# A change to a kernel

A Trainium2 kernel in Tile for eight cores. Each change is traced through the code before it is run; then its result is given, and at the end why.

## The inputs

From the reference program:

~~~python
D_MODEL = 2048
BATCH = 1
SEQ = 512
DEPTH = 1
EXPAND = 2
D_MIX = EXPAND * D_MODEL
W_CONV = D_MIX // 2
W_ATTN = D_MIX - W_CONV
HEAD_DIM = 128
N_HEADS = W_ATTN // HEAD_DIM
CONV_WIDTH = 31
Q_BLOCK = 128
LN_EPS = 1e-5
DN_ALPHA = (2.0 * DEPTH) ** 0.25
DN_BETA = (8.0 * DEPTH) ** -0.25
SPLIT_SIZES = (
    W_CONV,
    W_CONV,
    W_CONV,
    W_ATTN,
    W_ATTN,
    W_ATTN,
    N_HEADS,
    W_ATTN,
)
D_IN = sum(SPLIT_SIZES)
kernel_name = "hybrid_conformer_conv_fox_attn_deepnorm"
_drawn_inputs = setup_float32
def setup_float32(seed: int = 0) -> dict:
    key = jax.random.key(0)
    ks = jax.random.split(key, 12)
    x = jax.random.normal(ks[0], (BATCH, SEQ, D_MODEL), jnp.float32)
    w_in = jax.random.normal(ks[1], (D_MODEL, D_IN), jnp.float32) * D_MODEL ** -0.5
    b_small = 0.02 * jax.random.normal(ks[2], (D_IN,), jnp.float32)
    b_forget = 2.0 + 2.0 * jax.random.uniform(ks[3], (N_HEADS,), jnp.float32)
    f_off = sum(SPLIT_SIZES[:6])
    b_in = b_small.at[f_off:f_off + N_HEADS].set(b_forget)
    w_dw = jax.random.normal(ks[4], (CONV_WIDTH, W_CONV), jnp.float32) * CONV_WIDTH ** -0.5
    b_dw = 0.02 * jax.random.normal(ks[5], (W_CONV,), jnp.float32)
    g_conv_norm = 1.0 + 0.05 * jax.random.normal(ks[6], (W_CONV,), jnp.float32)
    b_conv_norm = 0.02 * jax.random.normal(ks[7], (W_CONV,), jnp.float32)
    w_out = jax.random.normal(ks[8], (D_MIX, D_MODEL), jnp.float32) * (D_MIX ** -0.5) * DN_BETA
    b_out = 0.02 * jax.random.normal(ks[9], (D_MODEL,), jnp.float32)
    g_post = 1.0 + 0.05 * jax.random.normal(ks[10], (D_MODEL,), jnp.float32)
    b_post = 0.02 * jax.random.normal(ks[11], (D_MODEL,), jnp.float32)
    return {"x": x, "w_in": w_in, "b_in": b_in, "w_dw": w_dw, "b_dw": b_dw,
            "g_conv_norm": g_conv_norm, "b_conv_norm": b_conv_norm,
            "w_out": w_out, "b_out": b_out, "g_post": g_post, "b_post": b_post}
def setup_float32(seed=0):
    import zlib
    import numpy as np
    out = dict(_drawn_inputs(seed))
    spreads = {}
    factors = {'b_dw': 8.0, 'g_conv_norm': 7.41, 'b_conv_norm': 28.145, 'b_out': 3.336, 'b_post': 2.912}
    for name, (base, spread) in spreads.items():
        noise = np.random.default_rng([zlib.crc32(name.encode()), seed]).standard_normal(out[name].shape)
        drawn = base * np.exp(spread * noise) if base else spread * noise
        out[name] = __import__('jax').numpy.asarray(drawn.astype(out[name].dtype))
    for name, factor in factors.items():
        out[name] = (out[name] * factor).astype(out[name].dtype)
    return out
def setup_inputs():
    return {k: jnp.asarray(v).astype(jnp.bfloat16) for k, v in setup_float32(0).items()}
~~~

## The kernel

This version passes the check below. Lines that stand in the diff are not repeated here, as marked.

~~~python
import math
import concourse.bass as bass
from concourse.libnrt import PhysicalAddress, get_dma_mask_from_physical, logical_to_physical_core_id
from concourse import mybir
F32 = mybir.dt.float32
BF16 = mybir.dt.bfloat16
ALU = mybir.AluOpType
ACTF = mybir.ActivationFunctionType
AX = mybir.AxisListType
ENG = mybir.EngineType
GROUPS = [list(range(8))]
ALL = ("core_a", "core_b", "hbm")
D = 2048
S = 512
EPS = 1e-5
ALPHA = 2.0 ** 0.25
SCALE = 1.0 / math.sqrt(128.0)
def input_shard_spec():
    return {
        "w_dw": (None, ALL),
        "b_dw": (ALL,),
        "g_conv_norm": (ALL,),
# ... lines 23 to 30 stand in the diff
    x, w_in, b_in = ins["x"], ins["w_in"], ins["b_in"]
    w_dw, w_out = ins["w_dw"], ins["w_out"]
    out = outs[0]
    x2 = x[0]
    with (
        tc.sbuf_pool(name="big", bufs=1) as big,
        tc.sbuf_pool(name="work", bufs=2) as work,
        tc.tile_pool(name="dram", bufs=1, space=bass.MemoryType.DRAM) as dpool,
        tc.psum_pool(name="ps", bufs=1) as ps,
    ):
        ident = big.tile([128, 128], BF16, name="ident")
# ... lines 42 to 49 stand in the diff
                                pattern=[[-1, 128]], channel_multiplier=1)
        tri = big.tile([128, 128], F32, name="tri")
        nc.gpsimd.memset(tri[:], 1.0)
        nc.gpsimd.affine_select(out=tri[:], in_=tri[:], compare_op=ALU.is_ge, fill=0.0, base=0,
# ... lines 54 to 61 stand in the diff
        nc.gpsimd.memset(inv8[:], 1.0 / D)
        sel_conv = big.tile([31, 4, 8], BF16, name="sel_conv")
# ... lines 64 to 78 stand in the diff
        pidp = nc.gpsimd.partition_id()
        xnt = big.tile([128, 4, D], BF16, name="xnt", tag="A")
# ... lines 81 to 95 stand in the diff
                nc.sync.dma_start(out=t[:, :, 256:258], in_=w3[:, :, bass.ds(pid * 2 + 12288, 2)])
        rows = big.tile([16, 256], BF16, name="rows")
        wd_sb = big.tile([31, 256], BF16, name="wd_sb")
        bvf = big.tile([128, 258], BF16, name="bvf")
        bsec = b_in[0:12288].rearrange("(s c) -> s c", c=2048)
        nc.gpsimd.dma_start(out=rows[0:6, :], in_=bsec[:, bass.ds(pidp * 256, 256)])
        nc.gpsimd.dma_start(out=rows[6:7, :], in_=b_in[bass.ds(pidp * 256 + 12304, 256)].unsqueeze(0))
# ... lines 103 to 112 stand in the diff
        nc.sync.dma_start(out=bvf[:, 0:256], in_=b_in[bass.ds(pid * 256 + 10240, 256)].partition_broadcast(128))
        nc.sync.dma_start(out=bvf[:, 256:258], in_=b_in[bass.ds(pid * 2 + 12288, 2)].partition_broadcast(128))
        load_w("q")
        load_w("k")
        load_w("ga")
        load_w("gc")
        wo = big.tile([128, 32, 256], BF16, name="wo")
# ... lines 120 to 128 stand in the diff
        sched.__enter__()
# ... lines 130 to 137 stand in the diff
                    kk = kg * 8 + j
                    nc.tensor.transpose(pt[:, j, :], xn[st][:, kk * 128:(kk + 1) * 128], ident[:])
# ... lines 140 to 168 stand in the diff
                if kk == 0:
                    box.append(mm_tile())
                p = box[0]
                nc.tensor.matmul(p[:], lhsT=W[name][:, kk, ct * 128:(ct + 1) * 128], rhs=xT[:, kk, :],
                                 start=kk == 0, stop=kk == 15)
                if kk == 15:
                    done(p)
            return [lambda kk=kk: step(kk) for kk in range(16)]
        def run(steps):
            for f in steps:
                f()
# ... lines 180 to 191 stand in the diff
                nc.scalar.activation(vb[:], pv[:], ACTF.Identity, bias=colv[:, ct, 0:1], scale=1.0)
# ... lines 193 to 200 stand in the diff
        vS = big.tile([128, 4, 256], BF16, name="vS")
        fl = big.tile([128, 2, 4], F32, name="fl")
        for st in range(4):
            p = mm_tile()
            for kk in range(16):
                nc.tensor.matmul(p[:, 0:258], lhsT=xT[:, kk, st * 128:(st + 1) * 128], rhs=W["v"][:, kk, :],
                                 start=kk == 0, stop=kk == 15)
            nc.vector.tensor_tensor(vS[:, st, :], p[:, 0:256], bvf[:, 0:256], ALU.add)
            nc.vector.tensor_tensor(fl[:, :, st], p[:, 256:258], bvf[:, 256:258], ALU.add)
        fa = big.tile([128, 8], F32, name="fa")
        fl2 = fl[:].rearrange("p h t -> p (h t)")
        nc.vector.scalar_tensor_tensor(fa[:], fl2, -1.0, fl2, ALU.mult, ALU.max)
        nc.scalar.activation(fa[:], fa[:], ACTF.Exp, scale=-1.0)
        nc.scalar.activation(fa[:], fa[:], ACTF.Ln, bias=1.0)
        lf = big.tile([128, 2, 4], F32, name="lf")
        nc.vector.scalar_tensor_tensor(lf[:].rearrange("p h t -> p (h t)"), fl2, 0.0, fa[:], ALU.min, ALU.subtract)
        lpre = big.tile([128, 2, 4], F32, name="lpre")
        nc.vector.memset(lpre[:], 0.0)
        for t in range(1, 4):
            nc.vector.tensor_tensor(lpre[:, :, t], lpre[:, :, t - 1], lf[:, :, t - 1], ALU.add)
        qT = big.tile([128, 2, S], BF16, name="qT")
        kT = big.tile([128, 2, S], BF16, name="kT")
        def q_done(h):
            return lambda p: nc.vector.tensor_scalar(qT[:, h, :], p[:], colv[:, h, 3:4], SCALE, ALU.add, ALU.mult)
        def k_done(h):
            return lambda p: nc.scalar.activation(kT[:, h, :], p[:], ACTF.Identity, bias=colv[:, h, 4:5], scale=1.0)
        run(proj_steps("q", 0, q_done(0)))
        pcum = ps.tile([8, 128], F32, name="pcum", tag="sm", bufs=1)
        nc.tensor.matmul(pcum[:], lhsT=lf[:].rearrange("p h t -> p (h t)"), rhs=tri[:], start=True, stop=False)
# ... lines 230 to 247 stand in the diff
        for ct in range(2):
            p = mm_tile()
            for b in range(8):
                for g4 in range(4):
                    g = ct * 4 + g4
                    nc.tensor.matmul(p[32 * g4:32 * g4 + 32, :], lhsT=wst[:, g * 8 + b, :],
                                     rhs=u4[:, g, 28 - 4 * b:28 - 4 * b + S], start=b == 0, stop=b == 7,
                                     tile_position=(0, 32 * g4))
# ... lines 256 to 261 stand in the diff
                t = work.tile([128, S], F32, name="tg")
                nc.scalar.activation(t[:], p[:], ACTF.Tanh, bias=hcol[:, ct, bi:bi + 1], scale=0.5)
                zb = work.tile([128, S], F32, name="vb")
                nc.scalar.activation(zb[:], p[:], ACTF.Identity, bias=colv[:, ct, bi:bi + 1], scale=1.0)
                g = big.tile([128, S], F32, name=f"g_{name}{ct}")
                nc.vector.scalar_tensor_tensor(g[:], t[:], 1.0, zb[:], ALU.add, ALU.mult)
                G[name, ct] = g
                if (name, ct) in after:
                    after[name, ct]()
            return f
        after = {}
        srow = big.tile([1, 2, 2, S], BF16, name="srow")
        srecv = big.tile([8, 2, 2, S], BF16, name="srecv")
        y = {}
        yg = {}
        yga = big.tile([128, 2, 8, S], BF16, name="yga", tag="A")
        ygc = big.tile([128, 2, 8, S], BF16, name="ygc")
        for i, nm in enumerate(("a0", "a1", "c0", "c1")):
            y[nm] = big.tile([128, S], BF16, name="y_" + nm)
            yg[nm] = (yga, ygc)[i // 2][:, i % 2]
        cctx = tc.collective(replica_groups=GROUPS, shared_outs=[srecv[:], yga[:], ygc[:]], sems=5, stream="y")
        cc = cctx.__enter__()
        def send_y(nm):
            sem = cc.sems[1 + list(yg).index(nm)]
# ... lines 286 to 293 stand in the diff
        def fl_(n):
            for _ in range(n):
                if fill:
                    fill.pop(0)()
        def conv_stats(i):
            src = (cb, cq)[i]
            p = ps.tile([128, S], F32, name="pS", tag="S", bufs=2)
            for ct in range(2):
                nc.tensor.matmul(p[0:1, :], lhsT=onesb[:], rhs=src[:, ct, :], start=ct == 0, stop=ct == 1)
# ... lines 303 to 320 stand in the diff
            nc.scalar.activation(var[:], var[:], ACTF.Exp, scale=-0.5)
            for ct in range(2):
# ... lines 323 to 335 stand in the diff
        st_ = {}
        def att_s(h, qb):
            nk = (qb + 1) * 128
            p = ps.tile([128, S], F32, name="pS", tag="S", bufs=2)
# ... lines 340 to 346 stand in the diff
            rs = work.tile([128, 1], F32, name="rs", bufs=3)
            nc.scalar.activation(pe[:, 0:nk], lg[:, 0:nk], ACTF.Exp, bias=mx[:], scale=1.0, accum_out=rs[:])
            nc.vector.tensor_scalar(rs[:], rs[:], 2.0, None, ALU.mult)
            nc.vector.reciprocal(rs[:], rs[:])
            nc.vector.tensor_scalar(pe[:, 0:nk], pe[:, 0:nk], rs[:], None, ALU.mult)
            st_[h, qb] = pe
        def att_pt(h, qb):
            pe = st_[h, qb]
            pt = ps.tile([128, 8, 128], BF16, name="pt", tag="tr", bufs=2)
            for kb in range(qb + 1):
                nc.tensor.transpose(pt[:, kb, :], pe[:, kb * 128:(kb + 1) * 128], ident[:])
            pts = work.tile([128, 4, 128], BF16, name="pts")
            nc.scalar.copy(pts[:, 0:qb + 1, :], pt[:, 0:qb + 1, :])
            st_[h, qb] = pts
        po = {}
        def att_pv(h, qb):
            nk = (qb + 1) * 128
            if qb == 0:
                po[h] = mm_tile()
            pts = st_[h, qb]
            for kb in range(qb + 1):
                nc.tensor.matmul(po[h][:, qb * 128:nk], lhsT=vS[:, kb, h * 128:(h + 1) * 128], rhs=pts[:, kb, :],
                                 start=kb == 0, stop=kb == qb)
# ... lines 370 to 383 stand in the diff
        att_s(0, 1)
        fl_(4)
        for i in range(2, 10):
            if i < 8:
                att_s(*SEQ[i])
            fl_(3)
            att_pt(*SEQ[i - 2])
# ... lines 391 to 402 stand in the diff
        cctx.__exit__(None, None, None)
        dummy = work.tile([1, 1], F32, name="dummy")
        nc.scalar.activation(dummy[:], y["c1"][0:1, 0:1], ACTF.Square)
# ... lines 406 to 412 stand in the diff
            if first:
                op[st] = mm_tile()
# ... lines 415 to 459 stand in the diff
                pa = PhysicalAddress.from_phys(phys0)
                if rank == 0:
                    total = 0
# ... lines 463 to 475 stand in the diff
                out_part(st, nm, first=i == 0)
# ... lines 477 to 503 stand in the diff
~~~

## The check

Each version is built for the chip and then run in the instruction-level simulator with its race detector on. The run must end, and the outputs must be finite and agree with the reference within bounds. A version can fail by a data race, a semaphore race, a deadlock, NaN or inf, wrong values, a read of memory that it has not written, or a refusal by the build. The simulator fills memory that was never written with NaN and refuses most reads of bytes that still belong to an earlier tile. Tile gives a tile its slot at its first write; tiles of one tag take their slots in the order in which the code first writes them, while other ready work may be reordered; a deadlock over slots is found when the kernel is built. The race detector takes semaphore waits and drains, with what follows from them, as order. Queue order serves between TensorE's matmuls and transposes, except in the row-tile case below; on another engine it does not order a compute instruction's write after an earlier compute instruction's read, whatever the distance. It also counts as data races, when nothing orders them, two engines on one PSUM bank and 32-partition quadrant, reads included; two matmuls from different row tiles of one tiling mode into one bank and quadrant; and two Pool instructions in which different Q7 cores both read or both write the same 16 partitions, the cores being counted from each operand's start partition. A wait on an engine's compute instruction covers its earlier compute instructions. Most reads of SBUF or PSUM bytes last written under another tensor's name are refused, padding included.

## Change 1, to the kernel above

~~~diff
--- before.py
+++ after.py
@@ -23,8 +23,6 @@
         "b_conv_norm": (ALL,),
         "w_out": (None, ALL),
         "b_out": (ALL,),
-        "g_post": (ALL,),
-        "b_post": (ALL,),
     }
 def kernel(tc, ins, outs):
     nc = tc.nc
@@ -42,8 +40,6 @@
         nc.gpsimd.memset(ident[:], 0.0)
         nc.gpsimd.affine_select(out=ident[:], in_=ident[:], compare_op=ALU.not_equal, fill=1.0, base=0,
                                 pattern=[[-1, 128]], channel_multiplier=1)
-        ident32 = big.tile([128, 128], F32, name="ident32")
-        nc.gpsimd.tensor_copy(ident32[:], ident[:])
         negmask = big.tile([128, 128], BF16, name="negmask")
         nc.gpsimd.memset(negmask[:], 0.0)
         nc.gpsimd.affine_select(out=negmask[:], in_=negmask[:], compare_op=ALU.is_ge, fill=-1e30, base=0,
@@ -54,8 +50,6 @@
                                 pattern=[[1, 128]], channel_multiplier=-1)
         ones32 = big.tile([128, 128], F32, name="ones32")
         nc.gpsimd.memset(ones32[:], 1.0)
-        neg1 = big.tile([8, 128], F32, name="neg1")
-        nc.gpsimd.memset(neg1[:], -1.0)
         onesb = big.tile([128, 1], BF16, name="onesb")
         nc.gpsimd.memset(onesb[:], 1.0)
         inv8 = big.tile([8, 128], BF16, name="inv8")
@@ -64,15 +58,6 @@
         nc.gpsimd.memset(sel_conv[:], 0.0)
         nc.gpsimd.affine_select(out=sel_conv[:], in_=sel_conv[:], compare_op=ALU.not_equal, fill=1.0, base=-30,
                                 pattern=[[1, 4], [4, 8]], channel_multiplier=1)
-        bdm = big.tile([8, 2, 4], F32, name="bdm")
-        nc.gpsimd.memset(bdm[:], 0.0)
-        nc.gpsimd.affine_select(out=bdm[:], in_=bdm[:], compare_op=ALU.not_equal, fill=1.0, base=0,
-                                pattern=[[-4, 2], [-1, 4]], channel_multiplier=1)
-        sel16 = big.tile([16, 2], F32, name="sel16")
-        nc.gpsimd.memset(sel16[:], 0.0)
-        for r in range(8):
-            nc.gpsimd.affine_select(out=sel16[:], in_=sel16[:], compare_op=ALU.not_equal, fill=1.0 / D, base=-2 * r,
-                                    pattern=[[-1, 2]], channel_multiplier=1)
         epsb = big.tile([128, 1], F32, name="epsb")
         nc.gpsimd.memset(epsb[:], EPS)
         pid = nc.sync.partition_id()
@@ -81,15 +66,18 @@
         xn = [xnt[:, i, :] for i in range(4)]
         def load_x(i):
             nc.sync.dma_start(out=xn[i], in_=x2[i * 128:(i + 1) * 128, :])
+        wu = big.tile([128, S], BF16, name="wu")
+        nc.vector.memset(wu[:], 0.0)
         OFF = dict(gv=0, gg=2048, gc=4096, q=6144, k=8192, v=10240, ga=12304)
         w3 = w_in[:, :].rearrange("(k p) c -> p k c", p=128)
         W = {}
-        def load_w(name, parts=2):
+        def load_w(name, parts=2, which=None):
             wd = 258 if name == "v" else 256
-            t = big.tile([128, 16, wd], BF16, name="w_" + name, tag="w", bufs=4)
-            W[name] = t
+            if name not in W:
+                W[name] = big.tile([128, 16, wd], BF16, name="w_" + name, tag="w", bufs=4)
+            t = W[name]
             n = 16 // parts
-            for j in range(parts):
+            for j in which or range(parts):
                 nc.sync.dma_start(out=t[:, j * n:(j + 1) * n, 0:256],
                                   in_=w3[:, j * n:(j + 1) * n, bass.ds(pid * 256 + OFF[name], 256)])
             if name == "v":
@@ -103,10 +91,12 @@
         for i, nm in enumerate(("b_dw", "g_conv_norm", "b_conv_norm")):
             nc.gpsimd.dma_start(out=rows[7 + i:8 + i, :], in_=ins[nm][:].unsqueeze(0))
         nc.gpsimd.dma_start(out=wd_sb[:], in_=w_dw[:, :])
-        load_x(0)
-        load_w("gg")
+        for hf in range(2):
+            nc.sync.dma_start(out=xn[0][:, hf * 1024:(hf + 1) * 1024], in_=x2[0:128, hf * 1024:(hf + 1) * 1024])
         load_x(1)
+        load_w("gg", 4, (0, 1))
         load_x(2)
+        load_w("gg", 4, (2, 3))
         load_x(3)
         load_w("gv")
         load_w("v")
@@ -120,9 +110,8 @@
         wo3 = w_out[:, :].rearrange("(k p) c -> p k c", p=128)
         for j in (2, 3, 0, 1):
             nc.sync.dma_start(out=wo[:, j * 8:(j + 1) * 8, :], in_=wo3[:, j * 8:(j + 1) * 8, :])
-        pvec = big.tile([128, 3, 256], BF16, name="pvec")
-        for i, nm in enumerate(("b_out", "g_post", "b_post")):
-            nc.sync.dma_start(out=pvec[:, i, :], in_=ins[nm][:].partition_broadcast(128))
+        pvec = big.tile([128, 256], BF16, name="pvec")
+        nc.sync.dma_start(out=pvec[:], in_=ins["b_out"][:].partition_broadcast(128))
         xr = big.tile([128, 4, 256], BF16, name="xr")
         nc.sync.dma_start(out=xr[:], in_=x2[:, bass.ds(pid * 256, 256)].rearrange("(t p) c -> p t c", p=128))
         sched = tc.manual_schedule(engines={ENG.PE})
@@ -130,8 +119,13 @@
         xT = big.tile([128, 16, S], BF16, name="xT", tag="B")
         def mm_tile():
             return ps.tile([128, S], F32, name="mm", tag="mm", bufs=3)
-        pgg = [mm_tile() for _ in range(2)]
-        for st in range(4):
+        def s_tile():
+            return ps.tile([128, S], F32, name="pS", tag="S", bufs=2)
+        warm = s_tile()
+        for _ in range(6):
+            nc.tensor.matmul(warm[:], lhsT=wu[:, 0:128], rhs=wu[:], start=True, stop=True)
+        pgg = [[mm_tile(), s_tile()] for _ in range(2)]
+        def x_tr(st):
             for kg in range(2):
                 pt = ps.tile([128, 8, 128], BF16, name="pt", tag="tr", bufs=2)
                 for j in range(8):
@@ -140,29 +134,41 @@
                 dst = xT[:, kg * 8:(kg + 1) * 8, st * 128:(st + 1) * 128]
                 nc.vector.tensor_copy(dst[:, 0:4, :], pt[:, 0:4, :])
                 nc.scalar.copy(dst[:, 4:8, :], pt[:, 4:8, :])
-            for ct in range(2):
-                for kk in range(16):
-                    nc.tensor.matmul(pgg[ct][:, st * 128:(st + 1) * 128], lhsT=W["gg"][:, kk, ct * 128:(ct + 1) * 128],
-                                     rhs=xT[:, kk, st * 128:(st + 1) * 128], start=kk == 0, stop=kk == 15)
+        def gg_mm(s0, s1, k0, k1):
+            for kk in range(k0, k1):
+                for ct in range(2):
+                    nc.tensor.matmul(pgg[ct][s0 // 256][:, s0 % 256:s0 % 256 + s1 - s0], lhsT=W["gg"][:, kk, ct * 128:(ct + 1) * 128],
+                                     rhs=xT[:, kk, s0:s1], start=kk == 0, stop=kk == 15)
+        x_tr(0)
+        x_tr(1)
+        gg_mm(0, 256, 0, 8)
+        x_tr(2)
+        gg_mm(256, 384, 0, 8)
+        gg_mm(0, 256, 8, 16)
+        gg_mm(256, 384, 8, 16)
+        x_tr(3)
+        gg_mm(384, 512, 0, 16)
         colv = big.tile([128, 2, 10], F32, name="colv")
         hcol = big.tile([128, 2, 10], F32, name="hcol")
-        for ct in range(2):
-            pc = ps.tile([128, 10], BF16, name="pc", tag="sm", bufs=1)
-            nc.tensor.transpose(pc[:], rows[0:10, ct * 128:(ct + 1) * 128], ident[0:10, 0:10])
-            nc.vector.tensor_copy(colv[:, ct, :], pc[:])
-        nc.vector.tensor_scalar(hcol[:], colv[:], 0.5, None, ALU.mult)
-        w4p = ps.tile([128, 8, 8], F32, name="w4p", tag="sm", bufs=1)
-        for j in range(4):
-            for g in range(8):
-                nc.tensor.matmul(w4p[32 * j:32 * j + 32, g, :], lhsT=wd_sb[:, 32 * g:32 * g + 32],
-                                 rhs=sel_conv[:, j, :], start=True, stop=True, tile_position=(0, 32 * j))
+        def col_vectors():
+            pc = ps.tile([128, 2, 10], BF16, name="pc", tag="sm", bufs=1)
+            for ct in range(2):
+                nc.tensor.transpose(pc[:, ct, :], rows[0:10, ct * 128:(ct + 1) * 128], ident[0:10, 0:10])
+            nc.vector.tensor_copy(colv[:], pc[:])
+            nc.vector.tensor_scalar(hcol[:], colv[:], 0.5, None, ALU.mult)
         w4 = big.tile([128, 64], F32, name="w4")
-        nc.vector.tensor_scalar(w4[:], w4p[:].rearrange("p a b -> p (a b)"), 0.5, None, ALU.mult)
         mask32 = big.tile([128, 32], F32, name="mask32")
-        nc.vector.tensor_reduce(mask32[:], ident[:].rearrange("p (j c) -> p c j", j=4), AX.X, ALU.add)
         wst = big.tile([128, 64, 32], BF16, name="wst")
-        nc.vector.tensor_tensor(wst[:], w4[:].unsqueeze(2).to_broadcast([128, 64, 32]),
-                                mask32[:].unsqueeze(1).to_broadcast([128, 64, 32]), ALU.mult)
+        def dw_weights():
+            w4p = ps.tile([128, 8, 8], F32, name="w4p", tag="sm", bufs=1)
+            for j in range(4):
+                for g in range(8):
+                    nc.tensor.matmul(w4p[32 * j:32 * j + 32, g, :], lhsT=wd_sb[:, 32 * g:32 * g + 32],
+                                     rhs=sel_conv[:, j, :], start=True, stop=True, tile_position=(0, 32 * j))
+            nc.vector.tensor_scalar(w4[:], w4p[:].rearrange("p a b -> p (a b)"), 0.5, None, ALU.mult)
+            nc.vector.tensor_reduce(mask32[:], ident[:].rearrange("p (j c) -> p c j", j=4), AX.X, ALU.add)
+            nc.vector.tensor_tensor(wst[:], w4[:].unsqueeze(2).to_broadcast([128, 64, 32]),
+                                    mask32[:].unsqueeze(1).to_broadcast([128, 64, 32]), ALU.mult)
         def proj_steps(name, ct, done):
             box = []
             def step(kk):
@@ -180,12 +186,15 @@
         u = big.tile([128, 2, 544], BF16, name="u")
         nc.gpsimd.memset(u[:, :, 0:32], 0.0)
         tg = []
-        for ct in range(2):
-            t = work.tile([128, S], F32, name="tg")
-            nc.scalar.activation(t[:], pgg[ct][:], ACTF.Tanh, bias=hcol[:, ct, 1:2], scale=0.5)
-            tg.append(t)
+        def glu_tanh():
+            for ct in range(2):
+                t = work.tile([128, S], F32, name="tg")
+                for hf in range(2):
+                    nc.scalar.activation(t[:, hf * 256:hf * 256 + 256], pgg[ct][hf][:, 0:256], ACTF.Tanh,
+                                         bias=hcol[:, ct, 1:2], scale=0.5)
+                tg.append(t)
         u_d = dpool.tile([256, 544], BF16, name="u_d")
-        u4 = big.tile([128, 8, 540], BF16, name="u4")
+        u4 = big.tile([128, 8, 540], BF16, name="u4", tag="U")
         def glu_done(ct):
             def f(pv):
                 vb = work.tile([128, S], F32, name="vb")
@@ -193,8 +202,13 @@
                 nc.vector.scalar_tensor_tensor(u[:, ct, 32:544], tg[ct][:], 1.0, vb[:], ALU.add, ALU.mult)
                 nc.gpsimd.dma_start(out=u_d[ct * 128:(ct + 1) * 128, :], in_=u[:, ct, :])
             return f
-        for ct in range(2):
-            run(proj_steps("gv", ct, glu_done(ct)))
+        steps = proj_steps("gv", 0, glu_done(0)) + proj_steps("gv", 1, glu_done(1))
+        run(steps[:8])
+        col_vectors()
+        glu_tanh()
+        run(steps[8:24])
+        dw_weights()
+        run(steps[24:])
         for j in range(4):
             nc.gpsimd.dma_start(out=u4[32 * j:32 * j + 32, :, :],
                                 in_=u_d[:, 4 - j:544 - j].rearrange("(g c) s -> c g s", c=32))
@@ -230,18 +244,12 @@
         nc.tensor.matmul(pcum[:], lhsT=lpre[:].rearrange("p h t -> p (h t)"), rhs=ones32[:], start=False, stop=True)
         cumr = big.tile([8, 128], F32, name="cumr")
         nc.vector.tensor_copy(cumr[:], pcum[:])
-        bds = []
-        for h in range(2):
-            bd = work.tile([8, 4, 128], F32, name="bd")
-            nc.vector.tensor_tensor(bd[:], cumr[:].unsqueeze(1).to_broadcast([8, 4, 128]),
-                                    bdm[:, h, :].unsqueeze(2).to_broadcast([8, 4, 128]), ALU.mult)
-            bds.append(bd)
+        cum_d = dpool.tile([8, 128], F32, name="cum_d")
+        nc.sync.dma_start(out=cum_d[:, :], in_=cumr[:])
+        cumb = big.tile([128, 2, S], F32, name="cumb")
+        nc.sync.dma_start(out=cumb[:].rearrange("p h s -> p (h s)"),
+                          in_=cum_d[:, :].rearrange("a b -> (a b)").partition_broadcast(128))
         run(proj_steps("k", 0, k_done(0)))
-        ncb = big.tile([128, 2, S], F32, name="ncb")
-        for h in range(2):
-            pn = ps.tile([128, S], F32, name="pS", tag="S", bufs=2)
-            nc.tensor.matmul(pn[:], lhsT=neg1[:], rhs=bds[h][:].rearrange("p t k -> p (t k)"), start=True, stop=True)
-            nc.scalar.copy(ncb[:, h, :], pn[:])
         c_sb = big.tile([128, 2, S], F32, name="c_sb")
         cb = big.tile([128, 2, S], BF16, name="cb")
         cq = big.tile([128, 2, S], BF16, name="cq")
@@ -256,6 +264,9 @@
             nc.scalar.activation(c_sb[:, ct, :], p[:], ACTF.Identity, bias=colv[:, ct, 7:8], scale=1.0)
             nc.scalar.activation(cq[:, ct, :], p[:], ACTF.Square, bias=colv[:, ct, 7:8], scale=1.0)
             nc.vector.tensor_copy(cb[:, ct, :], c_sb[:, ct, :])
+        gb = big.tile([128, 2, D], BF16, name="gb", tag="U")
+        for i, nm in enumerate(("g_post", "b_post")):
+            nc.sync.dma_start(out=gb[:, i, :], in_=ins[nm][:].partition_broadcast(128))
         G = {}
         def gate_done(name, ct, bi):
             def f(p):
@@ -286,8 +297,6 @@
             inc = cc.remote_dma_broadcast_einops(yg[nm], y[nm][:], remote_sem=sem, repeat="R p s -> S p R s")
             cc.wait_inc(sem, inc, acquire=[yg[nm]])
         fill = []
-        fill += proj_steps("q", 1, q_done(1))
-        fill += proj_steps("k", 1, k_done(1))
         for nm, bi in (("ga", 6), ("gc", 2)):
             for ct in range(2):
                 fill += proj_steps(nm, ct, gate_done(nm, ct, bi))
@@ -303,18 +312,18 @@
             nc.scalar.copy(srow[:, 0, i, :], p[0:1, :])
             nc.vector.tensor_tensor(srow[:, 1, i, :], p[0:1, :], srow[:, 0, i, :], ALU.subtract)
         cn = {}
-        def conv_norm():
-            pm = ps.tile([128, S], F32, name="pS", tag="S", bufs=2)
+        mean = big.tile([128, S], F32, name="mean")
+        msq = big.tile([128, S], F32, name="msq")
+        var = big.tile([128, S], F32, name="var")
+        def conv_norm_a():
+            pm = s_tile()
             for i in range(2):
                 nc.tensor.matmul(pm[:], lhsT=inv8[:], rhs=srecv[:, i, 0, :], start=i == 0, stop=i == 1)
-            pe2 = ps.tile([128, S], F32, name="pS", tag="S", bufs=2)
+            pe2 = s_tile()
             for i in range(2):
                 nc.tensor.matmul(pe2[:], lhsT=inv8[:], rhs=srecv[:, i, 1, :], start=i == 0, stop=i == 1)
-            mean = big.tile([128, S], F32, name="mean")
             nc.scalar.copy(mean[:], pm[:])
-            msq = big.tile([128, S], F32, name="msq")
             nc.scalar.activation(msq[:], pm[:], ACTF.Square)
-            var = big.tile([128, S], F32, name="var")
             nc.vector.tensor_tensor(var[:], pe2[:], msq[:], ALU.subtract)
             nc.vector.tensor_scalar(var[:], var[:], 0.0, EPS, ALU.max, ALU.add)
             nc.scalar.activation(var[:], var[:], ACTF.Ln)
@@ -323,13 +332,15 @@
                 d = c_sb[:, ct, :]
                 nc.gpsimd.tensor_tensor(d, d, mean[:], ALU.subtract)
                 nc.gpsimd.tensor_tensor(d, d, var[:], ALU.mult)
-                t = work.tile([128, S], F32, name="tg")
-                nc.scalar.activation(t[:], d, ACTF.Tanh, bias=hcol[:, ct, 9:10], scale=hcol[:, ct, 8:9])
-                zb = work.tile([128, S], F32, name="vb")
-                nc.scalar.activation(zb[:], d, ACTF.Identity, bias=colv[:, ct, 9:10], scale=colv[:, ct, 8:9])
-                t2 = big.tile([128, S], F32, name=f"cn{ct}")
-                nc.vector.scalar_tensor_tensor(t2[:], t[:], 1.0, zb[:], ALU.add, ALU.mult)
-                cn[ct] = t2
+        def conv_norm_b(ct):
+            d = c_sb[:, ct, :]
+            t = work.tile([128, S], F32, name="tg")
+            nc.scalar.activation(t[:], d, ACTF.Tanh, bias=hcol[:, ct, 9:10], scale=hcol[:, ct, 8:9])
+            zb = work.tile([128, S], F32, name="vb")
+            nc.scalar.activation(zb[:], d, ACTF.Identity, bias=colv[:, ct, 9:10], scale=colv[:, ct, 8:9])
+            t2 = big.tile([128, S], F32, name=f"cn{ct}")
+            nc.vector.scalar_tensor_tensor(t2[:], t[:], 1.0, zb[:], ALU.add, ALU.mult)
+            cn[ct] = t2
         def y_conv(ct):
             nc.vector.scalar_tensor_tensor(y[f"c{ct}"][:], cn[ct][:], 0.25, G["gc", ct][:], ALU.mult, ALU.mult)
             send_y(f"c{ct}")
@@ -340,7 +351,7 @@
             nc.tensor.matmul(p[:, 0:nk], lhsT=qT[:, h, qb * 128:nk], rhs=kT[:, h, 0:nk], start=True, stop=False)
             nc.tensor.matmul(p[:, qb * 128:nk], lhsT=ident[:], rhs=negmask[:], start=False, stop=True)
             lg = work.tile([128, S], F32, name="lg")
-            nc.vector.tensor_tensor(lg[:, 0:nk], p[:, 0:nk], ncb[:, h, 0:nk], ALU.add)
+            nc.vector.tensor_tensor(lg[:, 0:nk], p[:, 0:nk], cumb[:, h, 0:nk], ALU.subtract)
             mx = work.tile([128, 1], F32, name="mx")
             nc.vector.tensor_reduce(mx[:], lg[:, 0:nk], AX.X, ALU.max, negate=True)
             pe = work.tile([128, S], BF16, name="pe", bufs=3)
@@ -370,14 +381,19 @@
         def y_attn(h):
             nc.vector.tensor_tensor(y[f"a{h}"][:], po[h][:], G["ga", h][:], ALU.mult)
             send_y(f"a{h}")
-        fl_(8)
+        q1 = proj_steps("q", 1, q_done(1))
+        run(q1[:8])
         conv_stats(0)
         conv_stats(1)
         inc = cc.remote_dma_broadcast_einops(srecv[:].rearrange("p a b s -> p (a b s)"),
                                              srow[:].rearrange("p a b s -> p (a b s)"),
                                              remote_sem=cc.sems[0], repeat="R p c -> S (R p) c")
         cc.wait_inc(cc.sems[0], inc, acquire=[srecv[:]])
-        fl_(8)
+        run(q1[8:])
+        k1 = proj_steps("k", 1, k_done(1))
+        run(k1[:8])
+        conv_norm_a()
+        run(k1[8:])
         SEQ = [(h, qb) for h in range(2) for qb in range(4)]
         att_s(0, 0)
         fl_(4)
@@ -391,12 +407,10 @@
             fl_(3)
             att_pv(*SEQ[i - 2])
             if i == 5:
-                fl_(1)
                 y_attn(0)
-            if i == 4:
-                conv_norm()
+            if i in (6, 7):
+                conv_norm_b(i - 6)
         y_attn(1)
-        fl_(80 - 73)
         y_conv(0)
         fl_(200)
         y_conv(1)
@@ -406,7 +420,7 @@
         nc.scalar.activation(dummy[:], dummy[:], ACTF.Sqrt)
         tres = big.tile([128, 4, 256], F32, name="tres")
         for st in range(4):
-            nc.vector.scalar_tensor_tensor(tres[:, st, :], xr[:, st, :], ALPHA, pvec[:, 0, :], ALU.mult, ALU.add)
+            nc.vector.scalar_tensor_tensor(tres[:, st, :], xr[:, st, :], ALPHA, pvec[:], ALU.mult, ALU.add)
         KBASE = dict(a0=16, a1=17, c0=0, c1=1)
         op = {}
         def out_part(st, nm, first=False, last=False):
@@ -415,45 +429,18 @@
             for R in range(8):
                 nc.tensor.matmul(op[st][:, 0:256], lhsT=yg[nm][:, R, st * 128:(st + 1) * 128],
                                  rhs=wo[:, KBASE[nm] + 2 * R, :], start=first and R == 0, stop=last and R == 7)
-        strow = big.tile([2, 4, 128], F32, name="strow")
-        strecv = [big.tile([16, 128], F32, name=f"strecv{st}") for st in range(4)]
-        fin = big.tile([128, 4, 7, 256], BF16, name="fin", tag="B")
+        fin = big.tile([128, 4, 8, 130], F32, name="fin", tag="B")
         nc.gpsimd.memset(fin[:], 0.0)
-        o = [big.tile([128, 256], BF16, name=f"o{st}") for st in range(4)]
-        tctx = tc.collective(replica_groups=GROUPS, shared_outs=[t[:] for t in strecv] + [fin[:]], sems=8, stream="t")
+        tctx = tc.collective(replica_groups=GROUPS, shared_outs=[fin[:]], sems=4, stream="t")
         ct_ = tctx.__enter__()
-        rr = {}
+        def rv(st, r):
+            return fin[:, st, r, 0:128].bitcast(BF16)
         def tail_a(st):
-            r = work.tile([128, 256], F32, name="r", bufs=4)
-            stats = work.tile([128, 2], F32, name="stats", bufs=4)
-            nc.vector.scalar_tensor_tensor(r[:], op[st][:, 0:256], 1.0, tres[:, st, :], ALU.mult, ALU.add,
-                                           accum_out=stats[:, 0:1])
+            nc.vector.scalar_tensor_tensor(rv(st, 0), op[st][:, 0:256], 1.0, tres[:, st, :], ALU.mult, ALU.add,
+                                           accum_out=fin[:, st, 0, 128:129])
             sq = work.tile([128, 256], F32, name="sq")
-            nc.scalar.activation(sq[:], r[:], ACTF.Square, accum_out=stats[:, 1:2])
-            rr[st] = (r, stats)
-        def tail_b(st):
-            r, stats = rr[st]
-            pst = ps.tile([2, 128], F32, name="pst", tag="sm", bufs=1)
-            nc.tensor.transpose(pst[:], stats[:], ident32[:])
-            nc.vector.tensor_copy(strow[:, st, :], pst[:])
-            inc = ct_.remote_dma_broadcast_einops(strecv[st][:], strow[:, st, :], remote_sem=ct_.sems[st],
-                                                  repeat="R p c -> S (R p) c")
-            ct_.wait_inc(ct_.sems[st], inc, acquire=[strecv[st][:]])
-        def tail_c(st):
-            r, _ = rr[st]
-            pms = ps.tile([128, 2], F32, name="pms", tag="sm", bufs=1)
-            nc.tensor.matmul(pms[:], lhsT=strecv[st][:], rhs=sel16[:], start=True, stop=True)
-            ms = work.tile([128, 2], F32, name="ms")
-            nc.vector.tensor_copy(ms[:], pms[:])
-            a = work.tile([128, 256], F32, name="a")
-            rstd = work.tile([128, 1], F32, name="rstd")
-            nc.vector.scalar_tensor_tensor(rstd[:], ms[:, 0:1], ms[:, 0:1], ms[:, 1:2], ALU.mult, ALU.subtract)
-            nc.vector.tensor_scalar(rstd[:], rstd[:], 0.0, -1.0, ALU.min, ALU.mult)
-            nc.scalar.activation(rstd[:], rstd[:], ACTF.Sqrt, bias=epsb[:])
-            nc.vector.scalar_tensor_tensor(a[:], r[:], ms[:, 0:1], pvec[:, 1, :], ALU.subtract, ALU.mult)
-            nc.vector.reciprocal(rstd[:], rstd[:])
-            nc.vector.scalar_tensor_tensor(o[st][:], a[:], rstd[:], pvec[:, 2, :], ALU.mult, ALU.add)
-            sem = ct_.sems[4 + st]
+            nc.scalar.activation(sq[:], rv(st, 0), ACTF.Square, accum_out=fin[:, st, 0, 129:130])
+            sem = ct_.sems[st]
             for arm in tc.SwitchCoreId([ENG.Pool], n=128):
                 rank = arm.logical % 8
                 phys0 = logical_to_physical_core_id(arm.logical - rank, arm.node_id_4, trn_type="TRN2")
@@ -463,13 +450,42 @@
                     for r2 in range(1, 8):
                         ph = logical_to_physical_core_id(arm.logical + r2, arm.node_id_4, trn_type="TRN2")
                         total += bin(get_dma_mask_from_physical(ph, phys0)).count("1")
-                    ct_.wait_inc(sem, total, acquire=[fin[:]])
+                    if st == 0:
+                        ct_.wait_entry_barrier(synchronizes=[])
+                    ct_.wait_inc(sem, total, acquire=[fin[:, st, 1:8, :]])
                 else:
-                    ct_.remote_dma(fin[:, st, rank - 1, :], o[st][:], remote_sem=sem, pid=pa.pnc, routing_id=pa.rid,
-                                   dma_engine_mask=get_dma_mask_from_physical(arm.pa.phys, phys0))
-        def store(st):
-            nc.sync.dma_start(out=out[0, st * 128:(st + 1) * 128, 0:256], in_=o[st][:])
-            nc.sync.dma_start(out=out[0, st * 128:(st + 1) * 128, 256:2048], in_=fin[:, st, :, :].rearrange("p r c -> p (r c)"))
+                    ct_.remote_dma(fin[:, st, rank, :], fin[:, st, 0, :], remote_sem=sem, pid=pa.pnc,
+                                   routing_id=pa.rid, dma_engine_mask=get_dma_mask_from_physical(arm.pa.phys, phys0))
+        def norm(st):
+            tot = work.tile([128, 2], F32, name="tot")
+            nc.vector.tensor_reduce(tot[:], fin[:, st, :, 128:130].rearrange("p r j -> p j r"), AX.X, ALU.add)
+            ms = work.tile([128, 2], F32, name="ms")
+            nc.vector.tensor_scalar(ms[:], tot[:], 1.0 / D, None, ALU.mult)
+            rstd = work.tile([128, 1], F32, name="rstd")
+            nc.vector.scalar_tensor_tensor(rstd[:], ms[:, 0:1], ms[:, 0:1], ms[:, 1:2], ALU.mult, ALU.subtract)
+            nc.vector.tensor_scalar(rstd[:], rstd[:], 0.0, -1.0, ALU.min, ALU.mult)
+            nc.scalar.activation(rstd[:], rstd[:], ACTF.Sqrt, bias=epsb[:])
+            nc.vector.reciprocal(rstd[:], rstd[:])
+            nmr = work.tile([128, 1], F32, name="nmr")
+            nc.vector.scalar_tensor_tensor(nmr[:], ms[:, 0:1], -1.0, rstd[:], ALU.mult, ALU.mult)
+            o = work.tile([128, D], BF16, name="o")
+            for c in range(4):
+                r = fin[:, st, 2 * c:2 * c + 2, 0:128].bitcast(BF16)
+                oc = o[:, c * 512:(c + 1) * 512].rearrange("p (r f) -> p r f", r=2)
+                g = gb[:, 0, c * 512:(c + 1) * 512].rearrange("p (r f) -> p r f", r=2)
+                b = gb[:, 1, c * 512:(c + 1) * 512].rearrange("p (r f) -> p r f", r=2)
+                if c == 3:
+                    a = work.tile([128, 2, 256], F32, name="a")
+                    nc.vector.scalar_tensor_tensor(a[:], r, ms[:, 0:1], g, ALU.subtract, ALU.mult)
+                    nc.vector.scalar_tensor_tensor(oc, a[:], rstd[:], b, ALU.mult, ALU.add)
+                else:
+                    t = work.tile([128, 2, 256], BF16, name="t")
+                    nc.scalar.activation(t[:], r, ACTF.Identity, bias=nmr[:], scale=rstd[:])
+                    nc.vector.tensor_tensor(t[:], t[:], g, ALU.mult)
+                    nc.vector.tensor_tensor(oc, t[:], b, ALU.add)
+                if c % 2:
+                    nc.sync.dma_start(out=out[0, st * 128:(st + 1) * 128, (c - 1) * 512:(c + 1) * 512],
+                                      in_=o[:, (c - 1) * 512:(c + 1) * 512])
         ORD = ("a0", "a1", "c0", "c1")
         for st in (0, 1):
             for i, nm in enumerate(ORD[:3]):
@@ -477,27 +493,13 @@
         for st in (0, 1):
             out_part(st, "c1", last=True)
             tail_a(st)
-        for i, nm in enumerate(ORD):
-            out_part(2, nm, first=i == 0, last=i == 3)
-            if i == 0:
-                tail_b(0)
-                tail_b(1)
-            if i == 2:
-                tail_c(0)
-                store(0)
-                tail_c(1)
-                store(1)
-        tail_a(2)
-        for i, nm in enumerate(ORD):
-            out_part(3, nm, first=i == 0, last=i == 3)
-            if i == 0:
-                tail_b(2)
-            if i == 2:
-                tail_c(2)
-                store(2)
-        tail_a(3)
-        tail_b(3)
-        tail_c(3)
-        store(3)
+        for st in (2, 3):
+            for i, nm in enumerate(ORD):
+                out_part(st, nm, first=i == 0, last=i == 3)
+            if st == 2:
+                norm(0)
+            tail_a(st)
+            norm(st - 1)
+        norm(3)
         tctx.__exit__(None, None, None)
         sched.__exit__(None, None, None)
~~~

### Trace

1. The hunks in order.
 - Specs of `g_post` and `b_post` dropped; `ident32`, `neg1`, `bdm`, `sel16` removed.
 - `wu` added; `load_w` takes `which`; x and gg loads split; `pvec` becomes `[128, 256]`.
 - `pgg` becomes four PSUM tiles in tags `mm` and `S`, with `warm` in `S`; transposes and gg matmuls interleave.
 - `pc` covers both halves; column vectors, tanh and depthwise weights move among the gv steps; `u4` gets tag `U`.
 - `ncb` is replaced by `cumb` through DRAM `cum_d`; `gb` (tag `U`) takes the full post-norm vectors.
 - q1 and k1 leave `fill`; `conv_norm` is split in two.
 - `fin` becomes `[128, 4, 8, 130]` F32 with values and statistics; the statistics exchange goes, the sems drop to 4, rank 0 waits an entry barrier, and `norm` replaces `tail_b` and `tail_c`.

2. Do the removed constants keep readers? `ident32` fed `pst`, `neg1` and `bdm` fed `pn`, and `sel16` fed `pms`. All three consumers go. `epsb`, `ones32` and `inv8` stay. `g_post` is now unsharded, so `ins[nm][:]` has 2048 values, which fits `gb[:, i, :]`.

3. Does gg load every part? `parts=4` gives n=4; `(0, 1)` fills kk 0..7 and `(2, 3)` fills 8..15. The second call finds `name` in `W` and reuses the tile. First writes in tag `w` run gg, gv, v, q, then k waits for gg's release. The first k-half of gg needs only the first call. Sound.

4. PSUM: mm 3 + S 2 + tr 2 + sm 1 = 8 banks. `warm` takes S slot 0; `pgg[0][1]` slot 1; `pgg[1][1]` needs slot 0, free after the sixth warm matmul, since nothing reads `warm`. `wu` is memset before that. Tag mm holds `pgg[0][0]`, `pgg[1][0]` and gv ct 0. Step 16 of the gv list needs a fourth tile; `glu_tanh()` stands after step 7 and frees the first. Its `hcol` comes from `col_vectors()` just before it. The conv-stat S tiles come later still. No cycle.

5. Can a `start` clear an open group? `gg_mm(0, 256, 0, 8)` opens columns 0:256 of `pgg[ct][0]`. `gg_mm(256, 384, 0, 8)` opens columns 0:128 of the other bank. Both close at kk=15. Only then does `gg_mm(384, 512, 0, 16)` start columns 128:256 of that second bank. The Trainium skill's page "PSUM — Partial Sum Buffer" says a first matmul clears bits over the whole bank, not data; the finished columns keep theirs. In `pc`, ten 2-byte elements at byte offset 0 or 20 form aligned pairs.

6. Is tanh whole? Halves hf=0,1 write 0:256 and 256:512 of `t`, from `pgg[ct][hf][:, 0:256]`, with all 256 columns written. `glu_done(0)` fires at step 15, after `tg` has both entries. `wst` is made at step 24, before the conv.

7. `cumb`: row h*4+t of `cumr` goes to `cum_d`, flattened to h*512+t*128+k, the `h s` order of the target. The read follows the write through a tracked DRAM tile, as for `u_d`. The sign turns with `ALU.subtract`. Could the sync queue block on it? Loads k, ga and gc ahead of it wait for gg, gv and v matmuls, all before q0 and `pcum` in PE order. It cannot close a loop.

8. `gb` needs u4's slot: 8192 bytes against 8640. u4's readers are the conv matmuls, and both halves of `gb` are written whole before `norm`. The slot handover is tracked.

9. Fill counts: `fill` holds 64 steps. 4+4 precede the loop; each trip takes 3+3. After i=5, 32 are done, so `G["ga", 0]` (step 16) exists for `y_attn(0)`. After i=9, 56 are done: ga1 (32) and gc0 (48) exist for `y_attn(1)` and `y_conv(0)`. `fl_(200)` ends gc1 before `y_conv(1)`. `conv_norm_b(0)` and `(1)` run at i=6 and 7, so `cn` is ready.

10. Does the early `conv_norm_a` deadlock across cores? PE there waits for `srecv`. Each core sends `srow` after q1[:8] and `conv_stats`, depending on no remote data. Its two S tiles follow the two stat tiles, which the `srow` ops read out. Pool's subtract and multiply precede the a0 wait in the code. No mutual wait arises.

11. Tail layout: `rv(st, 0)` is 128 F32 words seen as 256 BF16, with sums in words 128 and 129, accumulated in F32. VectorE fills the value and sum, ScalarE reads the value and writes word 129, and then `remote_dma` sends all 130 words. Rank r lands in slot r, and `norm` reads slots 2c and 2c+1 as columns c*512 on: the right order. On other ranks slots 1..7 are memset zeros, so no unwritten read there.

12. Is rank 0's `fin` ready for remote writes? It is in `shared_outs` and memset before the collective, as before; slot B waits for `xT`. What took the entry handshake was the statistics broadcast, now gone; rank 0 never sends, and gets `ct_.wait_entry_barrier(synchronizes=[])`. The other ranks' first collective operation is `remote_dma`. How it takes the barrier inside an arm is not printed; nothing shown contradicts it. Remote slots 1..7 are disjoint from local slot 0, so tail_a(0) need not be ordered with arrivals.

13. Semaphores: on rank 0 the tail's increments of sem st come from the seven senders for that st; the total is their mask popcounts. One sem per st, one wait each, acquiring `fin[:, st, 1:8, :]` before `norm(st)`.

14. Order: `norm(0)` stands before `tail_a(2)`, but needs only the others' `tail_a(0)`, which precedes it everywhere. `op[3]` needs mm slot three tiles back, freed by `tail_a(0)`. No loop.

15. Arithmetic: rstd² is 1/(E[x²]−mean²+eps), clamped first; `nmr` is −mean·rstd. Chunk 3 computes (r−mean)·g·rstd+b, and the others (r·rstd+nmr)·g+b. The extra BF16 roundings are each about the size of the output's own.

16. Space: growth is `wu` 1024, `fin` 256 over `xT`, `o` about 6 KiB net, `a` 2048 and `t` 2048. Removals: `bd` 4096, `r` 4096, `strecv` 2048, `strow` 2048, `pvec` 1024 and constants. The total does not grow.

17. Every traced place closes except the unseen form of the barrier in step 12. The riskiest new access is the remote write into rank 0's `fin`; `shared_outs=[fin[:]]` with the entry barrier that the senders' `remote_dma` takes and `ct_.wait_inc(sem, total, acquire=[fin[:, st, 1:8, :]])` closes it. The forecast is that the version passes.

Verdict before the run: it passes the check (chance of passing: 79 in 100).

### Result

The version passed the check.

## Why change 1 passed

A near version read memory that it had not written, or went out of bounds:

~~~text
concourse.bass_interp.WorkerFailure: Worker process crashed during simulation: 2 (exit code 1), 3 (exit code 1), 4 (exit code 1), 5 (exit code 1), 6 (exit code 1), 7 (exit code 1), 8 (exit code 1)
Worker 2 raised RuntimeError: Attempt to read data for sbuf tensor fin_1073 (id: 125) accessed memory that's potentially conflicting with
- xT_189 (line 119, id: 29)
(The other workers' errors are in this exception's `raised`, and on stderr.)
~~~

From that version to this one:

~~~diff
--- before.py
+++ after.py
@@ -431,4 +431,5 @@
                                  rhs=wo[:, KBASE[nm] + 2 * R, :], start=first and R == 0, stop=last and R == 7)
         fin = big.tile([128, 4, 8, 130], F32, name="fin", tag="B")
+        nc.gpsimd.memset(fin[:], 0.0)
         tctx = tc.collective(replica_groups=GROUPS, shared_outs=[fin[:]], sems=4, stream="t")
         ct_ = tctx.__enter__()
~~~

The easiest place to break was the read of `fin` on ranks that receive nothing. Every rank runs `norm(st)`, which reduces `fin[:, st, :, 128:130]` and reads slots 2c and 2c+1 for c = 0 to 3, all eight slots. `tail_a` writes only slot 0 locally, and `ct_.remote_dma(fin[:, st, rank, :], ...)` goes to rank 0 alone. On the seven other ranks slots 1 to 7 are therefore written by nothing except `nc.gpsimd.memset(fin[:], 0.0)`.

`fin` shares tag `B` with `xT` and takes its bytes: 16640 against 16384 per partition. The check refuses most reads of bytes last written under another tensor's name; that rule is in the check's text, and the message shows such a read refused.

The near version differs by that memset only. Workers 2 to 8 crashed and worker 1 is not listed. Worker 2's message names `fin_1073` against `xT_189`; the seven crashed workers are likely ranks 1 to 7, and the first refused read is likely `norm(0)`'s reduction, since the message names no instruction.

On rank 0 the seven senders fill slots 1 to 7 whole, 130 words each, and `acquire=[fin[:, st, 1:8, :]]` makes its later reads wait for the count. No chip run of the near version is shown.

The trace in hindsight. The forecast was right. Step 11 decided it: "On other ranks slots 1..7 are memset zeros, so no unwritten read there" rests on the memset whose absence broke the near version. The recounts hold: 8 PSUM banks, 64 fill steps with 32 spent after i=5 and 56 after i=9, 8192 bytes of `gb` in 8640, `fin` 256 bytes over `xT`.

Step 12 rested on lines not printed: how the entry barrier is taken in an arm, and that the statistics broadcast took it before. The pass settles in the simulator that the barrier form builds and that the remote writes raise no race; it does not show which operation took the handshake before. Step 17 ranked that remote write as riskiest; the near version shows how closely the reads on the other ranks depend on one memset.

To carry over. When a gather to one core lets every core run the code that reads the receive buffer, check on the non-receiving cores who writes each slot read, under that tile's name, above all where the tile reuses another's bytes through a shared tag.
